# A change to a kernel

A Trainium2 kernel in raw Bass. Each change is traced through the code before it is run; then its result is given, and at the end why.

## The inputs

From the reference program:

~~~python
D_MODEL = 2048
BATCH = 1
SEQ = 128
DEPTH = 2
DEC_BATCH = 1
DEC_SEQ = 128
PAST_LEN = 128
GRID_W = 64
N_MIXERS = 2
NA_HEADS = 16
NA_HEAD_DIM = D_MODEL // NA_HEADS
WIN_ROWS_MAX = 8
WIN_COLS = 16
Q_COL_BLOCK = 16
K_COL_BAND = Q_COL_BLOCK + WIN_COLS
CTX_Q_BLOCK = 128
SSM_D_INNER = 2 * D_MODEL
SSM_HEAD_DIM = 64
SSM_HEADS = SSM_D_INNER // SSM_HEAD_DIM
SSM_GROUPS = 8
SSM_STATE = 128
SSM_CONV = 3
SSM_CHUNK = 128
SSM_CONV_DIM = SSM_D_INNER + 2 * SSM_GROUPS * SSM_STATE
SSM_IN_DIM = SSM_D_INNER + SSM_CONV_DIM + 2 * SSM_HEADS
D_FF = 4 * D_MODEL
NORM_EPS = 1e-6
NEG_INF = -1e30
kernel_name = "hybrid_na_ssd_prefix_dit_step"
_drawn_inputs = setup_inputs
def setup_inputs(seed: int = 0) -> dict:
    key = jax.random.key(seed)
    ks = iter(jax.random.split(key, 40))
    f32 = jnp.float32
    n_attn = (DEPTH + 1) // 2
    n_ssm = DEPTH // 2
    nrm = lambda shape, s: jax.random.normal(next(ks), shape, f32) * s
    gain = lambda shape: 1.0 + nrm(shape, 0.02)
    dt0 = jnp.exp(jax.random.uniform(next(ks), (n_ssm, 2, SSM_HEADS), f32, math.log(1e-3), math.log(1e-1)))
    return {
        "x_prompt": nrm((BATCH, SEQ, D_MODEL), 1.0),
        "x_sample": nrm((DEC_BATCH, DEC_SEQ, D_MODEL), 1.0),
        "cache_attn_k": nrm((DEC_BATCH, n_attn, PAST_LEN, NA_HEADS, NA_HEAD_DIM), 1.0),
        "cache_attn_v": nrm((DEC_BATCH, n_attn, PAST_LEN, NA_HEADS, NA_HEAD_DIM), 1.0),
        "state_ssm": nrm((DEC_BATCH, n_ssm, 2, SSM_HEADS, SSM_HEAD_DIM, SSM_STATE), 0.3),
        "c": nrm((DEC_BATCH, D_MODEL), 1.0),
        "c_ctx": nrm((D_MODEL,), 1.0),
        "mod_w": nrm((DEPTH, D_MODEL, 6 * D_MODEL), 0.5 * D_MODEL ** -0.5),
        "mod_b": nrm((DEPTH, 6 * D_MODEL), 0.02),
        "norm_mix": gain((DEPTH, D_MODEL)),
        "norm_mlp": gain((DEPTH, D_MODEL)),
        "mlp_w1": nrm((DEPTH, D_MODEL, D_FF), D_MODEL ** -0.5),
        "mlp_w2": nrm((DEPTH, D_FF, D_MODEL), D_FF ** -0.5),
        "na_wqkv": nrm((n_attn, D_MODEL, 3 * D_MODEL), D_MODEL ** -0.5),
        "na_wo": nrm((n_attn, D_MODEL, D_MODEL), D_MODEL ** -0.5),
        "na_rpb": nrm((n_attn, NA_HEADS, 2 * WIN_ROWS_MAX - 1, 2 * WIN_COLS - 1), 0.1),
        "ssm_w_in": nrm((n_ssm, D_MODEL, SSM_IN_DIM), D_MODEL ** -0.5),
        "ssm_conv_w": nrm((n_ssm, SSM_CONV, SSM_CONV_DIM), SSM_CONV ** -0.5),
        "ssm_conv_b": nrm((n_ssm, SSM_CONV_DIM), 0.02),
        "ssm_dt_bias": dt0 + jnp.log(-jnp.expm1(-dt0)),
        "ssm_a_log": jnp.log(jax.random.uniform(next(ks), (n_ssm, 2, SSM_HEADS), f32, 1.0, 16.0)),
        "ssm_d": 1.0 + nrm((n_ssm, 2, SSM_HEADS), 0.1),
        "ssm_norm": gain((n_ssm, SSM_D_INNER)),
        "ssm_w_out": nrm((n_ssm, SSM_D_INNER, D_MODEL), SSM_D_INNER ** -0.5),
        "final_norm": gain((D_MODEL,)),
    }
def setup_inputs(seed=0):
    import zlib
    import numpy as np
    out = dict(_drawn_inputs(seed))
    spreads = {}
    factors = {'norm_mlp': 4.452, 'na_rpb': 8.0, 'ssm_d': 4.258, 'ssm_norm': 8.0, 'final_norm': 2.85}
    for name, (base, spread) in spreads.items():
        noise = np.random.default_rng([zlib.crc32(name.encode()), seed]).standard_normal(out[name].shape)
        drawn = base * np.exp(spread * noise) if base else spread * noise
        out[name] = __import__('jax').numpy.asarray(drawn.astype(out[name].dtype))
    for name, factor in factors.items():
        out[name] = (out[name] * factor).astype(out[name].dtype)
    return out
~~~

## The kernel

This version passes the check below. Parts that the changes do not touch are left out, as marked.

~~~python
from contextlib import ExitStack
import numpy as np
import concourse.bass as bass
from concourse import mybir
F32 = mybir.dt.float32
F32R = mybir.dt.float32r
ALU = mybir.AluOpType
ACT = mybir.ActivationFunctionType
AX = mybir.AxisListType
P = 128
D = 2048
KT = D // P
SEQ = 128
TOK = 2 * SEQ
# ... lines 15 to 18 left out
DFF = 4 * D
D_INNER = 2 * D
SSM_HEADS = 64
SSM_GROUPS = 8
XT_TILES = D_INNER // P
XBC_TILES = XT_TILES + 2 * SSM_GROUPS
NORM_EPS = 1e-6
NEG = -1e30
CH_KT = 4
CH_N = 512
HALF = CH_KT // 2 * CH_N
RAW_SLOTS = 4
# ... lines 31 to 38 stand in the diff
def pat(s, k=0):
    chunks = []
    for typ in s:
        chunks.append((typ, k))
        k += typ == "L"
    return chunks
MIX = [("B", 0), ("dt", 0), ("C", 0), ("x", 0), ("x", 1), ("x", 2), ("B", 1), ("x", 3), ("C", 1), ("x", 4), ("z", 0),
       ("x", 5), ("z", 1), ("x", 6), ("z", 2), ("x", 7), ("z", 3), ("z", 4), ("z", 5), ("z", 6), ("z", 7)]
SCAN0 = 5
DT0 = 2
HALVES = 2 * SSM_GROUPS
CONVS = [m for m in MIX if m[0] not in ("z", "dt")]
AFTER_NORM = ("up0_0", "mix", "up1_0")
INTO_NORM = ("wo", "down0_3", "wout", "down1_3")
def mix_tile(kind, i):
    return 4 * i + {"x": 0, "z": 0, "B": XT_TILES, "C": XT_TILES + SSM_GROUPS, "dt": XBC_TILES}[kind]
def mix_col(kind, i):
    return (0 if kind == "z" else D_INNER) + mix_tile(kind, i) * P
class Phase:
    def __init__(self, name, kind, groups, w=None, k0=0, c0=0, operand=None, width=CH_N, **more):
        self.name, self.kind, self.groups, self.n = name, kind, groups, len(groups)
        self.w, self.k0, self.c0, self.operand, self.width = w, k0, c0, operand, width
        self.more = more
        self.has_l = any(t == "L" for t, _ in groups[0])
    def col0(self, rep):
        return mix_col(*MIX[rep]) if self.kind == "mix" else (rep % 8 if self.kind == "q" else rep) * self.width
    def wid(self, rep):
        return P if self.kind == "mix" and MIX[rep][0] == "dt" else self.width
    def l_at(self, rep):
        return [c for c, (t, _) in enumerate(self.groups[rep]) if t == "L"]
def layout(ins):
    (mod_w, w1, w2, wqkv, wo, w_in, w_out) = (ins[k] for k in (
        "mod_w", "mlp_w1", "mlp_w2", "na_wqkv", "na_wo", "ssm_w_in", "ssm_w_out"))
    ph = [Phase("mod", "mod", [pat("MMMM")] * 2)]
    quarters = [pat("L" + m, k) for k in range(4) for m in (("MM",) * 4 + ("M",) * 4 if k < 3 else ("M",) * 4 + ("",) * 4)]
    ph.append(Phase("q", "q", quarters, w=wqkv[0], c0=0, operand="HL"))
    mixed, plain = pat("MLMLMLML"), pat("LLLL")
# ... lines 76 to 88 stand in the diff
    for p in ph:
        p.T0, p.G0, p.t0 = t, g, []
        for chunks in p.groups:
            p.t0.append(t)
            t += len(chunks)
        g += p.n if p.has_l else 0
    return ph
def chunk_source(ins, p, rep, typ, q, m):
    if typ == "M":
        layer, g = MODS[m // 4]
        view = ins["mod_w"][layer].rearrange("(t p) n -> p t n", p=P)
        return view[:, 4 * (m % 4):4 * (m % 4) + 4, bass.ds(g * CH_N, CH_N)]
    view = p.w.rearrange("(t p) n -> p t n", p=P)
    return view[:, p.k0 + 4 * q:p.k0 + 4 * q + 4, bass.ds(p.c0 + p.col0(rep), p.wid(rep))]
def program(nc, ins, outs):
    ph = layout(ins)
    by_name = {p.name: p for p in ph}
    where = [(p, r, c) for p in ph for r in range(p.n) for c in range(len(p.groups[r]))]
    typ_of = [p.groups[r][c][0] for p, r, c in where]
    N_CHUNKS = len(where)
    nth = [typ_of[:T].count(typ_of[T]) for T in range(N_CHUNKS)]
    l_chunks = [T for T in range(N_CHUNKS) if typ_of[T] == "L"]
    assert typ_of.count("M") == 4 * len(MODS)
    def l_done(T):
        return 4 * sum(t == "L" for t in typ_of[:T])
    def by_block(p, rep, c):
        ls = p.l_at(rep)
        first = c == ls[0] and len(ls) == len(p.groups[rep]) and (rep or p.name not in AFTER_NORM)
        return c == ls[-1] or first or p.wid(rep) < CH_N
    def read_count(T, u):
        return 4 * nth[T] + 4 if by_block(*where[T]) else 4 * nth[T] + 2 * (u + 1)
    DL = nth[by_name["up0_0"].t0[1] + by_name["up0_0"].l_at(1)[0]]
    D0 = DL + 3
    def pieces_behind(i):
        return range(piece_at(i - D0), piece_at(i - D0 + 1)) if i >= D0 else range(0)
    def l_of_piece(k):
        return next(i for i in range(D0, len(l_chunks)) if k in pieces_behind(i))
    place_of, last_in, turn = [], [], 0
    seen = {}
    for T in l_chunks:
        p, rep, c = where[T]
        j = p.l_at(rep).index(c)
        if p.name in AFTER_NORM and rep == 0 and j < 2:
            at = 2 + j
        else:
            at, turn = turn, 1 - turn
# ... lines 135 to 142 stand in the diff
                if t == "M" and nth[p.t0[rep] + c] % 4 == 3]
    ctx = ExitStack()
    with ctx:
        base = (nc.sbuf_base + 31) // 32 * 32
        arena = ctx.enter_context(nc.sbuf_tensor("arena", [P, (nc.sbuf_usable_end - base - 64) // 4], F32))
        place = [base]
        def sb(name, shape, dt=F32, offset=None):
            at = place[0] if offset is None else offset
            size = 4
            for s in shape[1:]:
                size *= s
            if offset is None:
# ... lines 155 to 165 left out
        HL = sb("HL", [P, KT, 2 * TOK], F32R)
# ... lines 167 to 171 left out
        PAR = sb("PAR", [P, 5, P])
# ... lines 173 to 193 left out
        x_tok = sb("x_tok", [P, 2, D], offset=at_R)
# ... lines 195 to 204 left out
        ck = sb("ck", [P, D], offset=at_HL)
        cv = sb("cv", [P, D], offset=at_HL + 8192)
        v_tok = sb("v_tok", [P, 2, D], offset=at_HL + 16384)
        k_tok = sb("k_tok", [P, D], offset=at_R + 32768)
# ... lines 209 to 226 left out
        y_tok = sb("y_tok", [P, 2, D], offset=at_R)
# ... lines 228 to 231 left out
        STAT, MCOL, MROW = bank[5], bank[6], (bank[7], bank[4])
# ... lines 233 to 261 left out
        sq_sum, res_step = sem("sq_sum"), sem("res_step")
# ... lines 263 to 272 left out
        conv_step = sem("conv_step")
        bc_in = [[sem(f"bc_in{r}{d}") for d in range(2)] for r in range(2)]
        fx_t, ea_used = sem("fx_t"), sem("ea_used")
        ea_in = sem("ea_in")
        seg_a, dec_ready, mm_ready = (sem(n) for n in ("seg_a", "dec_ready", "mm_ready"))
        ea_ready, unit_pe, st_pe, st_sb = (sem(n) for n in ("ea_ready", "unit_pe", "st_pe", "st_sb"))
        st_done = [sem(f"st_done{d}") for d in range(2)]
        z_silu, ssq_step, ssq_sum = (sem(n) for n in ("z_silu", "ssq_step", "ssq_sum"))
        yo_pe, y_sb = sem("yo_pe"), sem("y_sb")
        ysq, ysq_pe, y_root, y_hi, y_op = (sem(n) for n in ("ysq", "ysq_pe", "y_root", "y_hi", "y_op"))
        xg_v, xg_a, f_t, f_sb, f_done = (sem(n) for n in ("xg_v", "xg_a", "f_t", "f_sb", "f_done"))
        y_v, y_a = sem("y_v"), sem("y_a")
# ... lines 285 to 291 stand in the diff
        def finished(rep):
            return {0: None, 1: None, DT0: 0}.get(rep, rep - 1)
        def conv_index(kind, i):
            return CONVS.index((kind, i)) + 1
        def l_T(p, rep, j):
            return p.t0[rep] + p.l_at(rep)[j]
        def norm_next(p, rep):
            return p.name in INTO_NORM and rep == p.n - 1
        def split_ahead(k, rep):
            p = ph[k]
            if rep + 1 < p.n:
                return l_T(p, rep + 1, 0) if p.has_l else None
            return l_T(ph[k + 1], 0, 0) if k + 1 < len(ph) else None
# ... lines 305 to 308 left out
        def _(sp):
# ... lines 310 to 327 left out
            for d in range(4 * len(MODS_D)):
                at = DL + 1 if d < 2 else l_of_piece(4 * (d - 2) + 3) + 3
                d_loads.setdefault(at, []).append(d)
            for T in range(N_CHUNKS):
                p, rep, c = where[T]
                typ, q = p.groups[rep][c]
                if T >= RAW_SLOTS:
                    if typ_of[T - RAW_SLOTS] == "L":
                        sp.wait_ge(lo_ready, 2 * (nth[T - RAW_SLOTS] + 1))
                    else:
                        sp.wait_ge(m_read, nth[T - RAW_SLOTS] + 1)
                n = p.wid(rep) if typ == "L" else CH_N
                dst = raw[:, T % RAW_SLOTS, 0:CH_KT * n].rearrange("p (t n) -> p t n", t=CH_KT)
                sp.dma_start(dst, chunk_source(ins, p, rep, typ, q, nth[T])).then_inc(raw_in[T % RAW_SLOTS], 16)
                if typ == "L" and nth[T] in d_loads:
                    for d in d_loads[nth[T]]:
# ... lines 344 to 347 left out
                        layer, g = MODS_D[d // 4]
                        view = ins["mod_w"][layer].rearrange("(t p) n -> p t n", p=P)
# ... lines 350 to 352 left out
                if p.kind == "mix" and h >= 0:
# ... lines 354 to 360 left out
            store_y(0, slice(0, D // 2))
            sp.wait_ge(y_a, 1)
            store_y(1, slice(0, D // 2))
            for part in range(2):
                sp.wait_ge(y_v, part + 2)
                sp.wait_ge(y_a, part + 2)
                for r in range(2):
                    store_y(r, slice(D // 2 + part * D // 4, D // 2 + (part + 1) * D // 4))
            sp.wait_ge(f_done, 96)
        @block.gpsimd
        def _(pool):
# ... lines 372 to 381 left out
            for s, parts in enumerate(row_sets):
                for a, r0, n in parts:
                    pool.dma_start(rows[r0:r0 + n, s, :], as_rows(a)).then_inc(rin, 16)
            pool.wait_ge(w_read, l_done(by_name["q"].t0[26]))
# ... lines 386 to 417 left out
            def store_state(g, d):
                pool.wait_ge(st_sb, 2 * g + d + 1)
                pool.dma_start(new_state[d, :, 4 * g:4 * g + 4, :], s_out[d]).then_inc(st_done[d], 16)
# ... lines 421 to 432 left out
            for rep in range(SCAN0 + 1, len(MIX) + 1):
                g = (rep - SCAN0) // 2
                if (rep - SCAN0) % 2:
                    store_state(g, 0)
                    store_state(g, 1)
                    if g + 1 < SSM_GROUPS:
                        load_states(g + 1)
                kind, i = MIX[rep - 1]
                if kind == "z":
                    add_squares(rep, i)
            pool.wait_ge(st_done[0], 16 * SSM_GROUPS)
            pool.wait_ge(st_done[1], 16 * SSM_GROUPS)
        @block.scalar
        def _(act):
# ... lines 447 to 451 left out
            def split(T):
                p, rep, c = where[T]
                n, k = CH_KT // 2 * p.wid(rep), nth[T]
                for u in range(2):
                    if u == 0:
                        act.wait_ge(raw_in[T % RAW_SLOTS], 16 * (T // RAW_SLOTS + 1))
                    if last_in[k] is not None:
                        act.wait_ge(w_read, read_count(last_in[k], u))
                    nc.scalar.activation(HI[place_of[k]][:, u * n:(u + 1) * n], raw[:, T % RAW_SLOTS, u * n:(u + 1) * n],
# ... lines 461 to 465 left out
            def square(b, p):
# ... lines 467 to 472 left out
                if p.name == "down1_3":
# ... lines 474 to 480 left out
            def phase(k, beside=None):
                p = ph[k]
                for rep in range(p.n):
                    for mg in rows_behind(p, rep, 0):
                        copy_rows(mg)
                    for j in range(1, len(p.l_at(rep))):
                        if rep or p.name not in AFTER_NORM:
                            split(l_T(p, rep, j))
                        for mg in rows_behind(p, rep, j):
                            copy_rows(mg)
# ... lines 491 to 495 left out
                        if j == 3 and p.name == "down1_3" and rep == 3:
# ... lines 497 to 503 left out
                    if norm_next(p, rep) and nxt is not None and early(ph[k + 1]) == 2:
                        split(l_T(ph[k + 1], 0, 1))
                    if beside:
                        beside(rep, len(p.l_at(rep)) - 1)
                    if p.name == "down1_3" and rep == 3:
                        y_part(3)
                    gi, width = p.G0 + rep, p.wid(rep)
                    for b in range(width // P):
                        act.wait_ge(w_read, 4 * nth[l_T(p, rep, -1)] + (b + 1 if width == CH_N else 4))
                        if width < CH_N:
                            nc.scalar.activation(dts[:, 1, :], bank[0][:, TOK:2 * TOK], ACT.Copy).then_inc(evac, 4)
                            continue
                        if gi:
                            act.wait_ge(group_out, gi)
                        g_sq = squares_before(p, rep)
                        if g_sq is not None:
                            act.wait_ge(ssq_sum, g_sq + 1)
                        nc.scalar.activation(U[:, b, :], bank[b][:, TOK:2 * TOK], ACT.Copy).then_inc(evac, 1)
                        if norm_next(p, rep) and b:
                            square(b - 1, p)
                    if norm_next(p, rep):
                        square(3, p)
            def copy_rows(mg):
                act.wait_ge(m_read, 4 * mg + 4)
                if mg:
                    act.wait_ge(m_cols, mg)
                nc.scalar.activation(m_rows[:, :], MROW[mg % 2][:, :], ACT.Copy).then_inc(m_rows_in, 1)
            def squares_before(p, rep):
                before = rep - 1 if p.kind == "mix" else len(MIX) - 1 if p.name == "wout" and rep == 0 else -1
                return MIX[before][1] if before >= 0 and MIX[before][0] == "z" else None
            norms = [0]
            def norm(layer, shift, p):
                k = norms[0]
                norms[0] += 1
                act.wait_ge(stat_ready, k + 1)
                nc.scalar.activation(r_tok, STAT[:, 0:2], ACT.Sqrt, scale=1.0 / D, bias=col[:, 3:4]).then_inc(rms_root, 1)
                for t in range(4):
                    if t >= early(p):
                        split(l_T(p, 0, t))
                    for u in range(2):
                        act.wait_ge(xr_ready, 5 + 5 * k + (u + 1 if t == 0 else t + 2))
                        tiles = slice(4 * t + 2 * u, 4 * t + 2 * u + 2)
                        for j in range(4 * t + 2 * u, 4 * t + 2 * u + 2):
                            for r in range(2):
                                c = slice(r * SEQ, (r + 1) * SEQ)
                                to = HL[:, j, c] if t == 0 else SQ[:, j, c]
                                i = nc.scalar.activation(to, SQ[:, j, c], ACT.Identity, scale=modA[:, j, r:r + 1],
                                                         bias=modv[:, layer, shift + j, r:r + 1])
                        if t:
                            link(i)
                            i = nc.scalar.activation(HL[:, tiles, 0:TOK], SQ[:, tiles, :], ACT.Copy)
                        i.then_inc(oper_hi, 1)
            def load_sqrt_table():
                nc.scalar.activation(col[:, 4:5], one[:, 0:1], ACT.Sqrt)
            def first_operand(k):
                act.wait_ge(mod_ready, k + 1)
                if k == 0:
                    for u in range(2):
                        act.wait_ge(xr_ready, u + 1)
                        for j in range(2 * u, 2 * u + 2):
                            for r in range(2):
                                c = slice(r * SEQ, (r + 1) * SEQ)
                                i = nc.scalar.activation(HL[:, j, c], SQ0[:, j, c], ACT.Identity, scale=modA[:, j, r:r + 1],
# ... lines 567 to 576 left out
                nc.scalar.activation(HL[:, 4 * k:4 * k + 4, 0:TOK], SQ0[:, 4 * k:4 * k + 4, :], ACT.Copy).then_inc(oper_hi, 1)
# ... lines 578 to 590 left out
            for r in range(2):
                i = nc.scalar.activation(junk[:, r * D:(r + 1) * D], x_tok[:, r, :], ACT.Square,
                                         accum_out=rbc[:, 2 + r:3 + r])
            link(i)
            nc.scalar.activation(r_tok, rbc[:, 2:4], ACT.Sqrt, scale=1.0 / D, bias=col[:, 3:4]).then_inc(rms_root, 1)
            copy_rows(0)
            copy_rows(1)
            split(l_T(ph[1], 0, 0))
            first_operand(0)
            q_phase = ph[1]
            for rep in range(32):
                k, g = rep // 8, rep % 8
                for mg in rows_done(q_phase, rep):
                    copy_rows(mg)
# ... lines 605 to 649 left out
            norm(0, 3 * KT, ph[4])
            for k in range(4, 12):
                phase(k)
            norm(1, 0, mix)
            def dt_part(rep, c):
                R = lambda j: dts[:, j, :]
                if (rep, c) == (0, 0):
                    act.wait_ge(bank_free, 4 * (mix.G0 + DT0 + 1))
# ... lines 658 to 690 left out
            def state_copies(g):
                for d in range(2):
                    act.wait_ge(st_pe, 2 * g + d + 1)
                    if g:
                        act.wait_ge(st_done[d], 16 * g)
# ... lines 696 to 702 left out
            def y_high(g):
                dst = (HL, HID)[g // 4]
                if g < 4:
                    act.wait_ge(w_read, l_done(mix_T(len(MIX) - 1, g) + 1))
                else:
                    act.wait_ge(unit_pe, 2 * HALVES)
                    act.wait_ge(yo_pe, 2 * SSM_GROUPS)
                act.wait_ge(group_out, mix.G0 + MIX.index(("z", g)) + 1)
# ... lines 711 to 714 left out
            def beside(rep, c):
# ... lines 716 to 720 left out
                kind, i = (None, 0) if finished(rep) is None else MIX[finished(rep)]
                gi = mix.G0 + rep - 1
# ... lines 723 to 744 left out
                elif c == 3 and kind in ("x", "B", "C"):
                    act.wait_ge(group_out, mix.G0 + rep)
                    t = mix_tile(kind, i)
                    nc.scalar.activation(ROOM[:, t:t + 4, :], ROOM[:, t:t + 4, :], ACT.Silu).then_inc(silu_out, 1)
                if rep == len(MIX) - 1 and c >= 1:
                    y_high(c - 1)
            def beside_wout(rep, c):
                if rep:
                    return
                if c < 3:
                    beside(len(MIX), c)
# ... lines 756 to 763 left out
            norm(1, 3 * KT, ph[14])
# ... lines 765 to 767 left out
            nc.scalar.activation(r_tok, STAT[:, 0:2], ACT.Sqrt, scale=1.0 / D, bias=col[:, 3:4]).then_inc(rms_root, 1)
            act.wait_ge(xr_ready, 21)
            nc.scalar.activation(y_tok[:, 1, 0:D // 2], y_tok[:, 1, 0:D // 2], ACT.Copy,
# ... lines 771 to 779 left out
        def _(dve):
# ... lines 781 to 786 left out
            def split(T):
                p, rep, c = where[T]
                n, k = CH_KT // 2 * p.wid(rep), nth[T]
                for u in range(2):
                    dve.wait_ge(hi_ready, 2 * k + u + 1)
                    s = slice(u * n, (u + 1) * n)
                    nc.vector.tensor_tensor(LO[place_of[k]][:, s], raw[:, T % RAW_SLOTS, s], HI[place_of[k]][:, s],
# ... lines 794 to 796 left out
                for gd in range(len(MODS_D)):
# ... lines 798 to 813 left out
            def own_bias(gd):
                dve.wait_ge(d_cols, gd + 1)
                layer, g = MODS_D[gd]
                bias = PAR[:, layer, 4 * g:4 * g + 4].unsqueeze(2).to_broadcast([P, 4, 2])
                link(nc.vector.tensor_tensor(modv[:, layer, 4 * g:4 * g + 4, :], DCOL.rearrange("p (b v) -> p b v", b=4),
                                             bias, ALU.add))
            E2_STEPS = {"w1": 2}
            def phase(k, beside=None):
                p = ph[k]
# ... lines 823 to 825 left out
                def finish(rep):
# ... lines 827 to 843 left out
                    elif p.kind == "w1":
# ... lines 845 to 855 left out
                def residual(rep, b):
                    layer, gate = p.more["layer"], p.more["gate"]
                    for r in range(2):
                        xt = X[:, 4 * rep + b, r * SEQ:(r + 1) * SEQ]
                        gt = modv[:, layer, gate + 4 * rep + b, r:r + 1]
# ... lines 861 to 867 left out
                def sum_squares(rep):
# ... lines 869 to 871 left out
                    if rep == 3:
                        nc.vector.tensor_tensor(SQ[:, 0:2, :], SQ[:, 0:2, :], SQ[:, 2:4, :], ALU.add).then_inc(sq_sum, 1)
# ... lines 874 to 877 left out
                for rep in range(p.n):
                    ls = p.l_at(rep)
                    for j in range(1, len(ls)):
                        if j == early(p) and rep:
                            if p.kind != "mix":
                                finish(rep - 1)
                            for mg in rows_done(p, rep - 1):
                                mod_bias(mg)
                        if rep or p.name not in AFTER_NORM:
# ... lines 887 to 889 left out
                        if j == 3 and p.name in INTO_NORM and rep >= 2:
                            sum_squares(rep)
                            if p.name == "down1_3":
# ... lines 893 to 897 left out
                    if norm_next(p, rep) and nxt is not None and early(ph[k + 1]) == 2:
                        split(l_T(ph[k + 1], 0, 1))
# ... lines 900 to 903 left out
                    elif beside:
                        beside(rep, len(ls) - 1)
                    gi, width = p.G0 + rep, p.wid(rep)
                    for b in range(width // P):
# ... lines 908 to 913 left out
                        if norm_next(p, rep):
                            finish_block(rep, b)
                            if b == 1:
                                for mg in rows_done(p, rep):
                                    mod_bias(mg)
                                scales(p)
                    if rep == p.n - 1 and not norm_next(p, rep):
                        if p.kind != "mix":
                            finish(rep)
                        if p.kind != "q":
                            for mg in rows_done(p, rep):
                                mod_bias(mg)
            def mod_bias(mg):
                dve.wait_ge(m_cols, mg + 1)
                layer, g = MODS[mg]
                bias = PAR[:, layer, 4 * g:4 * g + 4].unsqueeze(2).to_broadcast([P, 4, 2])
                out = modv[:, layer, 4 * g:4 * g + 4, :]
                strips = MCOL[:, :].rearrange("p (b s c) -> p b c s", b=4, s=4)[:, :, 0:2, :]
                link(nc.vector.reduce_sum(out, strips, AX.X))
                nc.vector.tensor_tensor(out, out, bias, ALU.add).then_inc(mod_out, 1)
            norms = [0]
            def scales(p):
                if p.name == "down1_3":
                    return
                layer, scale, gain = {"wo": (0, 4 * KT, PAR[:, 2, 96:112]), "down0_3": (1, KT, PAR[:, 1, 112:128]),
                                      "wout": (1, 4 * KT, PAR[:, 2, 112:128])}[p.name]
                if (layer, scale // 4 + 3) in MODS:
                    dve.wait_ge(mod_out, 2 + MODS.index((layer, scale // 4 + 3)))
                g = gain.unsqueeze(2).to_broadcast([P, KT, 2])
                link(nc.vector.scalar_tensor_tensor(modA[:, :, :], modv[:, layer, scale:scale + KT, :], 1.0, g,
# ... lines 944 to 947 left out
            def first_value(SQ, layer, shift, u, ready):
                dve.wait_ge(xr_ready, ready + u + 1)
                for j in range(2 * u, 2 * u + 2):
                    for r in range(2):
                        c = slice(r * SEQ, (r + 1) * SEQ)
                        i = nc.vector.tensor_scalar(U[:, j, c], SQ[:, j, c], modA[:, j, r:r + 1],
                                                    modv[:, layer, shift + j, r:r + 1], ALU.mult, ALU.add)
                link(i)
            def norm(layer, shift, p):
                k = norms[0]
                norms[0] += 1
                dve.wait_ge(rms_root, k + 2)
                nc.vector.reciprocal(r_tok, r_tok).then_inc(root_inv, 1)
                dve.wait_ge(root_all, k + 2)
                def times_r(j, n):
                    times_root(SQ, j, n)
                def value(u):
                    first_value(SQ, layer, shift, u, 5 + 5 * k)
                def low(t, u):
                    dve.wait_ge(oper_hi, 5 + 8 * k + 2 * t + u + 1)
                    tiles = slice(4 * t + 2 * u, 4 * t + 2 * u + 2)
                    v = U[:, 2 * u:2 * u + 2, :] if t == 0 else SQ[:, tiles, :]
                    nc.vector.tensor_tensor(HL[:, tiles, TOK:2 * TOK], v, HL[:, tiles, 0:TOK],
                                            ALU.subtract).then_inc(oper, 1)
                times_r(0, 2)
                times_r(2, 2)
                value(0)
                low(0, 0)
                times_r(4, 4)
                value(1)
                low(0, 1)
                if early(p) == 1:
                    split(l_T(p, 0, 1))
                low(1, 0)
                times_r(8, 4)
                low(1, 1)
                split(l_T(p, 0, 2))
                times_r(12, 4)
                low(2, 0)
                low(2, 1)
                split(l_T(p, 0, 3))
                low(3, 0)
                low(3, 1)
# ... lines 991 to 1007 left out
            def scale_ready(k):
                dve.wait_ge(mod_out, 2 + MODS.index((0, 4 + k)))
# ... lines 1010 to 1012 left out
            def first_low(k):
                dve.wait_ge(oper_hi, k + 2)
                s = slice(4 * k, 4 * k + 4)
                nc.vector.tensor_tensor(HL[:, s, TOK:2 * TOK], SQ0[:, s, :], HL[:, s, 0:TOK], ALU.subtract).then_inc(oper, 1)
# ... lines 1017 to 1024 left out
            for u in range(2):
# ... lines 1026 to 1028 left out
                nc.vector.tensor_tensor(HL[:, tiles, TOK:2 * TOK], U[:, tiles, :], HL[:, tiles, 0:TOK],
                                        ALU.subtract).then_inc(oper, 1)
                if u == 0:
                    split(l_T(ph[1], 0, 0))
            def beside_q(rep, c):
                k, g = rep // 8, rep % 8
                for mg in rows_done(ph[1], rep):
                    mod_bias(mg)
                    if MODS[mg][1] == 5 + k:
# ... lines 1038 to 1081 left out
            norm(0, 3 * KT, ph[4])
            for k in range(4, 12):
                phase(k)
            norm(1, 0, mix)
# ... lines 1086 to 1110 left out
            def conv(rep):
                kind, m = MIX[rep]
                gi, t0, n = mix.G0 + rep, mix_tile(kind, m), conv_index(kind, m)
                dve.wait_ge(bank_free, 4 * (gi + 2))
                def par(s, r0, b):
                    return PAR[:, s, r0 + t0 + b:r0 + t0 + b + 1]
                for b in range(4):
                    i = nc.vector.tensor_scalar(ROOM[:, t0 + b, :], U[:, b, :], par(2, 48, b), par(3, 48, b),
# ... lines 1119 to 1121 left out
                for b in range(4):
                    o = ROOM[:, t0 + b, :].rearrange("p (r t) -> p r t", r=2)
# ... lines 1124 to 1128 left out
                for b in range(4):
                    o = ROOM[:, t0 + b, :].rearrange("p (r t) -> p r t", r=2)
# ... lines 1131 to 1188 left out
            def y_low(g):
                dst = (HL, HID)[g // 4]
# ... lines 1191 to 1196 left out
            def beside(rep, c):
# ... lines 1198 to 1201 left out
                kind, m = (None, 0) if finished(rep) is None else MIX[finished(rep)]
# ... lines 1203 to 1212 left out
                if rep == len(MIX) - 1 and c >= 1:
                    y_low(c - 1)
            def beside_wout(rep, c):
                if rep:
                    return
                if c < 2:
                    beside(len(MIX), c)
# ... lines 1220 to 1226 left out
            norm(1, 3 * KT, ph[14])
# ... lines 1228 to 1233 left out
            nc.vector.tensor_scalar(y_tok[:, 0, 0:D // 2], y_tok[:, 0, 0:D // 2], r_tok[:, 0:1], None,
# ... lines 1235 to 1239 left out
                                                last_bank(j).rearrange("p (t g d) -> p t g d", t=2, g=2)[:, :, r, :],
                                                r_tok[:, r:r + 1], None, ALU.mult)
                i.then_inc(y_v, 1)
        @block.tensor
        def _(pe):
            def phase(k, ready, beside=None):
                p = ph[k]
                A = {"HL": (HL, HL), "HID": (HID, HID), "YY": (HL, HID), None: None}[p.operand]
                for s in range(p.n):
                    ls = p.l_at(s)
                    nb = p.wid(s) // P
                    chunks = list(enumerate(p.groups[s]))
# ... lines 1252 to 1258 stand in the diff
                                own_columns(gd)
                        at = place_of[nth[T]]
                        n = p.wid(s)
                        block_order = by_block(p, s, c)
                        halves = s == 0 and (p.name in AFTER_NORM and not block_order or p.kind == "q")
                        if not halves:
                            sem_, value = ready(q)
                            pe.wait_ge(sem_, value)
                        def products(b, kts):
                            for kt in kts:
                                hi = HI[at][:, kt * n + b * P:kt * n + (b + 1) * P]
                                lo = LO[at][:, kt * n + b * P:kt * n + (b + 1) * P]
                                first, last = c == ls[0] and kt == 0, c == ls[-1] and kt == 3
# ... lines 1272 to 1278 left out
                        def bank_wait(b):
                            if c == ls[0]:
                                pe.wait_ge(bank_free, 4 * (p.G0 + s) + b + 1)
                        if block_order:
                            for b in range(nb):
                                bank_wait(b)
                                if b == 0:
                                    for u in range(2):
                                        pe.wait_ge(lo_ready, 2 * nth[T] + u + 1)
                                        if halves:
                                            sem_, value = ready(q, u)
                                            pe.wait_ge(sem_, value)
                                        if u == 0:
                                            products(b, (0, 1))
# ... lines 1293 to 1298 stand in the diff
                                if halves:
                                    sem_, value = ready(q, u)
                                    pe.wait_ge(sem_, value)
                                for b in range(nb):
                                    if u == 0:
                                        bank_wait(b)
                                    i = products(b, (2 * u, 2 * u + 1))
                                i.then_inc(w_read, 2)
                        if beside:
                            beside(s, q)
            def own_columns(gd):
                pe.wait_ge(d_step, 16 * (gd + 1))
                for b in range(4):
# ... lines 1312 to 1317 left out
            def strips(T):
                m, mg = nth[T], nth[T] // 4
                pe.wait_ge(raw_in[T % RAW_SLOTS], 16 * (T // RAW_SLOTS + 1))
                if m % 4 == 0 and mg >= 2:
                    pe.wait_ge(m_rows_in, mg - 1)
                for kt in range(CH_KT):
                    at = 2 * (4 * (m % 4) + kt)
                    i = nc.tensor.matmul(MROW[mg % 2][32 * kt:32 * kt + 32, :], cond_w[:, at:at + 32],
                                         raw[:, T % RAW_SLOTS, kt * CH_N:(kt + 1) * CH_N],
                                         start=m % 4 == 0, stop=m % 4 == 3)
                i.then_inc(m_read, 1)
                if m % 4 == 1:
                    combine()
                read[0] = m + 1
            def combine():
                if combined[0] == read[0] // 4:
                    return
                mg = combined[0]
                combined[0] += 1
                pe.wait_ge(m_rows_in, mg + 1)
                pe.wait_ge(mod_out, mg + 1)
# ... lines 1339 to 1341 left out
            norms = [0]
            ones = one[:, 0:1].to_broadcast([P, P])
            def spread_root(k):
                pe.wait_ge(root_inv, k + 1)
                for r in range(2):
                    i = nc.tensor.matmul(RALL[:, r * SEQ:(r + 1) * SEQ], r_tok[:, r:r + 1].to_broadcast([P, P]), ident[:, :],
                                         start=True, stop=True)
                i.then_inc(root_all, 1)
            def mean_square(k, j):
                if j >= 12:
                    pe.wait_ge(sq_ready, 7 * k + 3 + j - 11)
                for r in range(2):
                    i = nc.tensor.matmul(STAT[:, r:r + 1], SQ[:, j, r * SEQ:(r + 1) * SEQ], one[:, 0:1],
# ... lines 1355 to 1367 stand in the diff
                    pe.wait_ge(f_sb, j - 2)
                turn(bank[(6, 7, 4)[j % 3]], j).then_inc(f_t, 1)
            def turn(to, j):
                for t in range(2):
                    i = turn_tile(to, 2 * j + t)
                return i
            def turn_tile(to, t):
                for r in range(2):
                    i = nc.tensor.transpose(to[:, (2 * (t % 2) + r) * P:(2 * (t % 2) + r + 1) * P],
                                            XG[:, t, r * SEQ:(r + 1) * SEQ], ident[:, :])
                return i
            def beside_last(s, q):
# ... lines 1380 to 1387 left out
            def last_norm():
                pe.wait_ge(sq_sum, 4)
                for j in (0, 1, 12, 13, 14, 15):
                    mean_square(3, j)
                    if j >= 12:
                        b = j - 12
                        pe.wait_ge(xg_a, b + 1)
                        if b % 2 == 0:
                            pe.wait_ge(bank_free, 4 * G_END["down1_3"] + b // 2 + 1)
# ... lines 1397 to 1403 left out
            strips(0)
            strips(1)
# ... lines 1406 to 1417 left out
            strips(2)
            strips(3)
# ... lines 1420 to 1427 left out
            for T in range(4, 8):
                strips(T)
# ... lines 1430 to 1478 left out
                nc.tensor.matmul(O[:, 128:256], v_tok[:, 1, hs], probT[:, h % 2, 128:256], start=True, stop=False)
                nc.tensor.matmul(O[:, 128:256], cv[:, hs], probT[:, h % 2, 256:384], start=False, stop=True).then_inc(o_ready, 1)
            pe.wait_ge(mod_out, rows_done(by_name["v"], 3)[0] + 2)
            p_ckT(0)
            p_ckT(1)
            for s in range(HEADS + 3):
                if s < HEADS:
                    p_scores(s)
                if s + 2 < HEADS:
                    p_ckT(s + 2)
                if 2 <= s < HEADS + 2:
                    p_probT(s - 2)
# ... lines 1491 to 1497 stand in the diff
                    phase(k0 + 2 * q_, lambda q, u=1, b=base_op[0]: (oper, b + 2 * q + u + 1))
# ... lines 1499 to 1505 stand in the diff
                    pe.wait_ge(gin, 96)
                    for n in range(2):
                        for r in range(2):
                            i = nc.tensor.transpose(bank[4][:, (2 * n + r) * P:(2 * n + r + 1) * P],
                                                    dts[:, 7 + n, r * SEQ:(r + 1) * SEQ], ident[:, :])
                    i.then_inc(dt_t, 1)
                elif (rep, c) == (1, 1):
                    pe.wait_ge(dt_p, 1)
                    for r in range(2):
                        for d in range(2):
                            i = nc.tensor.matmul(bank[5][64 * d:64 * d + 64, r * SEQ:(r + 1) * SEQ],
                                                 dts[:, 9, r * P + 64 * d:r * P + 64 * d + 64], tri[:, d, :],
# ... lines 1518 to 1525 left out
            def views(g):
                return ROOM[:, XT_TILES + g, :], ROOM[:, XT_TILES + SSM_GROUPS + g, :]
# ... lines 1528 to 1586 left out
                if h < 0:
                    return
                if c == 0:
                    scan_front(h)
                if c == 1 and h % 2:
                    old_state(h // 2, 1)
                if c == 3:
                    scan_back(h)
            def beside_wout(rep, c):
                if rep == 0 and c == 5:
                    pe.wait_ge(ssq_sum, SSM_GROUPS)
                    pe.wait_ge(y_sb, HALVES)
# ... lines 1599 to 1605 stand in the diff
_INS = ["x_prompt", "x_sample", "cache_attn_k", "cache_attn_v", "state_ssm", "c", "c_ctx", "mod_w", "mod_b",
        "norm_mix", "norm_mlp", "mlp_w1", "mlp_w2", "na_wqkv", "na_wo", "na_rpb", "ssm_w_in", "ssm_conv_w",
        "ssm_conv_b", "ssm_dt_bias", "ssm_a_log", "ssm_d", "ssm_norm", "ssm_w_out", "final_norm"]
_OUTS = [("y_prompt", (1, 128, 2048)), ("y_sample", (1, 128, 2048)), ("new_k", (1, 1, 128, 16, 128)),
         ("new_v", (1, 1, 128, 16, 128)), ("new_state", (1, 1, 2, 64, 64, 128))]
def constants():
    c = np.zeros((P, 7, P), np.float32)
    t = np.arange(P)
    c[:, 0] = np.eye(P)
    c[:, 1] = t[:, None] <= t[None, :]
    c[:, 2] = t[:, None] >= t[None, :]
    qc, kc = t[:, None] % GRID_W, t[None, :] % GRID_W
# ... lines 1618 to 1624 left out
def kernel(**inputs):
# ... lines 1626 to 1632 left out
    ins = {name[3:]: nc.dram_tensor(name, a.shape, _mybir.dt.from_np(a.dtype), kind="ExternalInput").ap()
# ... lines 1634 to 1638 left out
    return tuple(r.results[0][f"out_{name}"] for name, _ in _OUTS)
~~~

## The check

Each version is built for the chip and then run in the instruction-level simulator with its race detector on. The run must end, and the outputs must be finite and agree with the reference within bounds. A version can fail by a data race, a semaphore race, a deadlock, NaN or inf, wrong values, a read of memory that it has not written, or a refusal by the build. The simulator fills memory that was never written with NaN and refuses most reads of bytes that still belong to an earlier tile.

## Change 1, to the kernel above

~~~diff
--- before.py
+++ after.py
@@ -31,8 +31,8 @@
 MOD_BLOCKS = 6 * KT
 N_QUARTERS = DFF // D
 MODS = ([(0, 0), (0, 4)] + [(0, g) for k in range(3) for g in (k + 1, 5 + k, 8 + k)] + [(0, g) for g in range(11, 24)]
-        + [(1, g) for g in range(15)])
-MODS_D = [(1, g) for g in range(15, 24)]
+        + [(1, g) for g in range(14)] + [(1, 23)])
+MODS_D = [(1, g) for g in range(14, 23)]
 PIECES = 16 * len(MODS_D)
 def piece_at(i):
     return min(PIECES, 4 * max(i, 0) // 3)
@@ -76,13 +76,18 @@
     ph.append(Phase("v", "v", [mixed] * 4, w=wqkv[0], c0=2 * D, operand="HL"))
     ph.append(Phase("wo", "res", [mixed] * 4, w=wo[0], operand="HID", layer=0, gate=2 * KT))
     fewer = [pat("MLMLMLL"), pat("MLLMLL")] * 2
+    fewest = [pat("MLLMLL")] * 2 + [pat("MLLLL")] * 2
+    gap_first = {"up0_0": pat("LMMLMMLL"), "mix": pat("LLMMMMLL"), "up1_0": pat("LLMMMMLL")}
     for layer in range(2):
         if layer == 1:
-            ph.append(Phase("mix", "mix", [plain] * len(MIX), w=w_in[0], c0=0, operand="HL"))
+            ph.append(Phase("mix", "mix", [gap_first["mix"]] + [plain] * (len(MIX) - 1), w=w_in[0], c0=0, operand="HL"))
             ph.append(Phase("wout", "res", [pat("L" * 8)] * 4, w=w_out[0], operand="YY", layer=1, gate=2 * KT))
         for quarter in range(N_QUARTERS):
-            ph.append(Phase(f"up{layer}_{quarter}", "w1", [plain] * 4 if layer else fewer if quarter else [mixed] * 4,
-                            w=w1[layer], c0=quarter * D, operand="HL"))
+            if quarter == 0:
+                groups = [gap_first[f"up{layer}_0"]] + (fewer[:3] if layer == 0 else [plain] * 3)
+            else:
+                groups = [plain] * 4 if layer else fewer if quarter < 3 else fewest
+            ph.append(Phase(f"up{layer}_{quarter}", "w1", groups, w=w1[layer], c0=quarter * D, operand="HL"))
             ph.append(Phase(f"down{layer}_{quarter}", "res", fewer if layer == 0 and quarter < 3 else [plain] * 4,
                             w=w2[layer], k0=quarter * KT, operand="HID", layer=layer, gate=5 * KT))
     t = g = 0
@@ -135,8 +140,12 @@
         place_of.append(at)
         last_in.append(seen.get(at))
         seen[at] = T
+    def in_gap(p, rep):
+        return rep == 0 and p.name in AFTER_NORM
     def rows_behind(p, rep, j):
         done = [c for c, (t, _) in enumerate(p.groups[rep]) if t == "M" and nth[p.t0[rep] + c] % 4 == 3]
+        if in_gap(p, rep):
+            return rows_done(p, rep) if j == 0 else []
         return [nth[p.t0[rep] + c] // 4 for c in done if sum(t == "L" for t, _ in p.groups[rep][:c]) == j]
     def rows_done(p, rep):
         return [nth[p.t0[rep] + c] // 4 for c, (t, _) in enumerate(p.groups[rep])
@@ -285,7 +294,7 @@
         G_END = {p.name: p.G0 + p.n for p in ph if p.has_l}
         block = ctx.enter_context(nc.Block())
         def early(p):
-            return 1 if len(p.l_at(0)) < len(p.groups[0]) else 2
+            return 1 if len(p.l_at(1)) < len(p.groups[1]) else 2
         mix, wout = by_name["mix"], by_name["wout"]
         def mix_T(rep, c):
             return mix.t0[rep] + c
@@ -1252,7 +1261,8 @@
                     for c, (typ, q) in chunks[1:] + chunks[:1] if p.kind == "q" else chunks:
                         T = p.t0[s] + c
                         if typ == "M":
-                            strips(T)
+                            if not in_gap(p, s):
+                                strips(T)
                             continue
                         for gd in range(len(MODS_D)):
                             if nth[T] == l_of_piece(16 * gd + 15) + 2:
@@ -1293,6 +1303,10 @@
                                 products(b, (2, 3) if b == 0 else range(4)).then_inc(w_read, 4 // nb)
                                 if b == 1:
                                     combine()
+                                    if norm_next(p, s) and p.name != "down1_3":
+                                        pe.wait_ge(sq_sum, norms[0] + 1)
+                                        mean_square(norms[0], 0)
+                                        mean_square(norms[0], 1)
                         else:
                             for u in range(2):
                                 pe.wait_ge(lo_ready, 2 * nth[T] + u + 1)
@@ -1355,13 +1369,18 @@
                                          start=j == 0 and r == 0, stop=j == 15, skip_group_check=True)
                 if j == 15:
                     i.then_inc(stat_ready, 1)
-            def norm():
+            def norm(p):
                 k = norms[0]
                 norms[0] += 1
-                pe.wait_ge(sq_sum, k + 1)
-                for j in (0, 1, 12, 13, 14, 15):
+                m = [p.t0[0] + c for c, (typ, q) in enumerate(p.groups[0]) if typ == "M"]
+                strips(m[0])
+                for j in range(12, 16):
                     mean_square(k, j)
+                if p.name != "up0_0":
+                    strips(m[1])
                 spread_root(k + 1)
+                for T in m[1 if p.name == "up0_0" else 2:]:
+                    strips(T)
             def y_turn(j):
                 pe.wait_ge(xg_v, j // 2 + 1)
                 if j >= 3:
@@ -1491,7 +1510,7 @@
                 if s >= 3:
                     p_out(s - 3)
             phase(3, lambda q: (oper, 5 + 4 * (q + 1)))
-            norm()
+            norm(ph[4])
             base_op = [21]
             def mlp(k0):
                 for q_ in range(N_QUARTERS):
@@ -1499,7 +1518,7 @@
                     phase(k0 + 2 * q_ + 1, lambda q, g=ph[k0 + 2 * q_].G0: (group_out, g + q + 1),
                           beside_last if ph[k0 + 2 * q_ + 1].name == "down1_3" else None)
             mlp(4)
-            norm()
+            norm(mix)
             def dt_part(rep, c):
                 if (rep, c) == (0, 3):
                     pe.wait_ge(dt_v, 2)
@@ -1599,7 +1618,7 @@
                     nc.tensor.matmul(STAT[:, 0:TOK], ones, ssq[:, :], start=True, stop=True).then_inc(ysq_pe, 1)
             phase(12, lambda q, u=1: (oper, 29 + 2 * q + u + 1), beside)
             phase(13, lambda q: (y_op, q + 1), beside_wout)
-            norm()
+            norm(ph[14])
             base_op[0] = 37
             mlp(14)
             last_norm()
~~~

### Trace

1. The diff, hunk by hunk.
 - `MODS`/`MODS_D`: (1,14) moves to the D list and (1,23) moves to the end of `MODS`.
 - `layout`: new group strings for `up0_0`, `mix`, `up1_0` and `up0_3`.
 - `in_gap` is added, and `rows_behind` returns all rows at j = 0 in a gap.
 - `early` looks at group 1 in place of group 0.
 - PE `phase`: skips `strips` in a gap.
 - PE `phase`, block order: after `combine()` at `b == 1`, adds a wait on `sq_sum` and `mean_square` 0 and 1 into `STAT` (bank 5).
 - `norm(p)`: drops the `sq_sum` wait and j = 0, 1, and adds `strips` for the gap's M chunks (banks 7 and 4).
 - Three call sites pass the phase.

2. Do the M chunks still total 4 * 39? `MODS` has 2 + 9 + 13 + 14 + 1 = 39, so the assert wants 156. Up to the end of `wo`: mod 8, q 3 * 12 + 4 = 40, v 16, wo 16, which is 80. `up0_0` has 4 + 3 + 2 + 3 = 12. `up0_1` and `up0_2` have 20. `up0_3` has 2 + 2 + 1 + 1 = 6. `down0_0..2` have 30. `mix` and `up1_0` have 4 each. The sum is 80 + 76 = 156. Each changed group still has four L, so L indices, `DL` and `D0` do not move. The assert holds.

3. Are modulation columns ready in time? After `up0_3`, m = 148, so mg 0..36 are complete, which is (1,0)..(1,12). `mix` carries mg 37 = (1,13), and `up1_0` carries mg 38 = (1,23). `scales` for `down0_3` waits for (1,7), index 31, which is present. The 144 D pieces run behind 108 L chunks from `D0 = DL + 3`; layer 0 has 12 + 112 = 124 L chunks from `DL`, so the nine D groups end inside layer 0 and (1,14) is early enough. (1,23) is first needed as gate tiles 12..15 in `down1_0` rep 3; `mod_bias(38)` runs in `up1_0` rep 1. This closes.

4. Does the first gap run? `up0_0` rep 0 is `LMMLMMLL`: L at T0, T0+3, T0+6, T0+7, and M at T0+1, +2, +4, +5. `norm` reads m80 (T0+1), takes the squares, spreads the root, then reads m81, m82, m83. The load of T0+4 waits for the split of T0, which is made ahead at the end of `wo`. The load of T0+5 waits for m80, which `strips(m[0])` supplies. m80 wants `m_rows_in` at 19, that is copies 0..18 made; bank 7 was last mg 18's. `copy_rows(20)` comes at j = 0 of phase 4, after ACT's norm, and PE's `combine` for it comes at the last L. No cycle is seen there. The lines that place `RALL` and `m_rows` are left out.

5. Does the early `mean_square` work at the end of `wo`? PE adds `pe.wait_ge(sq_sum, norms[0] + 1)`, value 1. `wo` rep 3 is `MLMLMLML`, so `first` needs `len(ls) == len(p.groups[rep])`, 4 against 8: false. Only the last L is in block order. DVE posts `sq_sum` in `sum_squares(3)` at j == 3, after the split of that last L. PE, at b = 1 of the last L, has finished the three L chunks before it, so the splits could go through. This instance can be met.

6. Is the new block reached only in the last chunk elsewhere? It stands under `if block_order:` and `if b == 1:`, with the guard `norm_next(p, s) and p.name != "down1_3"` and nothing about `c`. `by_block` returns `c == ls[-1] or first or ...`, with `first = c == ls[0] and len(ls) == len(p.groups[rep]) and (rep or ...)`. `down0_3` has `[plain] * 4`, `LLLL`: at rep 3 and c = 0, 4 == 4 and rep is 3, so `first` is true. The block is therefore reached at c = 0 too. The same holds for `wout` rep 3, `"L" * 8`.

7. What does PE wait for at `down0_3` rep 3, c = 0, b = 1? `norms[0]` is 1 by then, since `norm(ph[4])` ran, so the wait is for `sq_sum` at 2. The printed increment is in `sum_squares` under `if rep == 3`, one per phase into a norm, in agreement with `last_norm` waiting for 4 over the four phases. `wo` gave the first. The second comes from `down0_3` rep 3, where DVE calls `sum_squares(rep)` only at `j == 3`.

8. Can DVE reach j == 3 while PE is held there? Let n be `nth` of the j = 0 chunk. Splits alternate between places 0 and 1 by `at, turn = turn, 1 - turn`, since `down0_3` is not in `AFTER_NORM`. So j = 2 takes the place of j = 0, and `last_in` for it is the T of j = 0. ACT's split of j = 2 does `act.wait_ge(w_read, read_count(last_in[k], u))`, and for a by-block chunk `read_count` is `4 * nth[T] + 4`, so 4n + 4 for both halves.

 PE in block order posts 1 per block (`4 // nb`, nb = 4). At the new wait, b = 0 and b = 1 have posted, so `w_read` is at most 4n + 2. Blocks 2 and 3 stand behind the wait on PE's own queue.

9. Could DVE pass j = 2 without ACT? DVE's split does `dve.wait_ge(hi_ready, 2 * k + u + 1)`, which ACT's split of that chunk posts. The three lines after `if rep or p.name not in AFTER_NORM:` in DVE's phase are left out; the matching ACT line is `split(l_T(p, rep, j))`, and PE needs `lo_ready` for every L chunk, so DVE splits j = 2 there before the j == 3 branch. The cycle is: PE at b = 1 waits for `sq_sum` 2; DVE must first split j = 2; that needs ACT's `hi_ready`; ACT needs `w_read` 4n + 4; and that needs PE's blocks 2 and 3. Could an increment from another engine break it? `w_read` is posted by PE alone in the printed lines. No printed line breaks it.

10. Remaining places. `mix`: mg 37 goes to bank 4, and `dt_part` writes bank 4 by transposes after `pe.wait_ge(dt_v, 2)`. PE's `combine` in `mix` rep 0's last chunk waits for `m_rows_in` 38, so ACT's copy of bank 4 precedes any later write. `early(mix)` reads group 1, all L, giving 2, as before. Had the run come past step 9, the products for j = 0, 1 would also be added to `STAT` by two passes, the first of them restarting it at j = 0; that is secondary.

11. Weighing. The count, the columns and the first gap hold. The held wait of steps 6 to 9 does not depend on timing: PE is blocked inside the first chunk of `down0_3` rep 3, on a sum that comes only after that chunk is entirely read. It should be met before the `mix` gap. The forecast is a hang of PE, ACT and DVE on one another.

Verdict before the run: it deadlocks (chance of passing: 4 in 100).

### Result

The version deadlocked.

~~~text
DeadlockException: Deadlock detected!
simulate(): machine quiescent with 55 timeline(s) still parked — deadlock:
  core 0 I-1511: parked on SemWait { wait: SyncWait { sync_type: semaphore, id: 160, ant_name: Some("dt_p"), wait_mode: sem_ge_imm, wait_value: Some(2), wait_reg: None }, receive_overhead_ns: 8 }
  core 0 I-20048: parked on SemWait { wait: SyncWait { sync_type: semaphore, id: 140, ant_name: Some("sq_sum"), wait_mode: sem_ge_imm, wait_value: Some(2), wait_reg: None }, receive_overhead_ns: 29 }
  core 0 I-3825: parked on SemWait { wait: SyncWait { sync_type: semaphore, id: 106, ant_name: Some("w_read"), wait_mode: sem_ge_imm, w
~~~

## Trying a fix

Steps 6 to 9 found this fault. I-20048's `sq_sum` wait for 2 is the PE wait added under `b == 1`; I-3825's `w_read` line is cut before its value and fits the ACT wait there. A repair must admit only the chunk `c == ls[-1]`.

~~~diff
--- before.py
+++ after.py
@@ -1304,5 +1304,5 @@
                                 if b == 1:
                                     combine()
-                                    if norm_next(p, s) and p.name != "down1_3":
+                                    if c == ls[-1] and norm_next(p, s) and p.name != "down1_3":
                                         pe.wait_ge(sq_sum, norms[0] + 1)
                                         mean_square(norms[0], 0)
~~~

At the last L chunk, DVE's `sum_squares(3)` depends only on chunks that PE has already read, so `sq_sum` 2 and then 3 arrive, and each norm sums tiles 0 and 1 once. The deadlock hid the gaps in `mix` and `up1_0`: `strips` there needs `cond_w`, `m_rows` and banks 4, 6 and 7 undisturbed, and their placement is partly left out. That is the main risk; the printed counts close. Chance of passing: 77 in 100.

The patched version failed with a data race.

~~~text
RaceCondition: Single-core race (core 0)
WRITE(m_rows_65) without proper synchronization with prior op READ(m_rows_65) that updates st_done0 to 128, but this WRITE only waited on st_done0 >= 112. The prior op is SDMA packets on SWDGE queue 0 (qPoolDynamic) engines 0,1,2,3,4,5,6,7,8,9,10,11,12,13,14,15 (#56 on engine 0).
Prior Instruction I-1605 :  PL DMACopy wait:S[st_sb]>=15 out=[dt.float32@out_new_state_set+458752:[[128, 128], [16384, 4], [1, 128]]] in=[dt.float32@m_rows_65_set:[[512, 128], [128, 4], [1, 128]]] queue=qPoolDynamic mode=Copy oob_is_err=True cce_op=AluOpType.bypass single_packet=False ant_dge_precooked=False  update:S[st_done0]+=16
Current Instruction I-5489 : ACT Activation wait:S[m_cols]>=38 out=[dt.float32@m_rows_65_set:[[512, 128], [1, 512]]] in=[dt.float32@bank7_set:[[512, 128], [1, 512]], 0, 1, 0] func=ActivationFunctionType.Copy  update:S[m_rows_in]++1
~~~

### A second try, on top of the first

The deadlock is gone; this race lay behind it. I-1605 is `store_state(7, 0)`: it waits for `st_sb` 15, which is 2 * 7 + 0 + 1, and its DMA reads `s_out[0]`, which the message shows on the bytes of `m_rows_65_set`. I-5489 is ACT's `copy_rows(38)`: it waits for `m_cols` 38 and rewrites those bytes from bank 7. ACT's last wait on `st_done[0]` is 16 * 7 = 112, in `state_copies(7)`, which covers the stores of groups 0 to 6. The eighth raises it to 128. The new `up1_0` group string and (1,23) at the end of `MODS` put `copy_rows(38)` behind the scan. A repair must wait for 16 * `SSM_GROUPS` there. Row 37 is copied in `mix` rep 0, before the scan, and must not wait so.

~~~diff
--- before.py
+++ after.py
@@ -537,4 +537,6 @@
                 if mg:
                     act.wait_ge(m_cols, mg)
+                if mg == len(MODS) - 1:
+                    act.wait_ge(st_done[0], 16 * SSM_GROUPS)
                 nc.scalar.activation(m_rows[:, :], MROW[mg % 2][:, :], ACT.Copy).then_inc(m_rows_in, 1)
             def squares_before(p, rep):
~~~

With the wait for 128, the eighth store has read `m_rows` before ACT writes it. Pool issues that store during the scan, and it needs nothing from `up1_0`, so the wait closes no cycle. The second direction's store reads `s_out[1]`, which the message does not place on `m_rows`. What is left is a silent overlay, for instance of `cond_w`, which `strips` reads again in `up1_0`; its placement is left out, so that could still give wrong values. Chance of passing: 77 in 100.

The patched version passed the check.

The runs bear out both diagnoses: the deadlock went with the first patch and the race with the second, whose version passed, though not on a chip. The patch cures both faults and keeps the whole change; the second wait holds ACT's queue at row 38's copy until the last first-direction state store has completed. The second try also names (1,23) as putting that copy behind the scan, but the group strings alone do so: `MODS` has 39 entries before and after, and its order only decides which columns row 38 carries. The overlay of `cond_w` feared in the last forecast was a guess at left-out lines; the pass shows no wrong values from it.

## Why change 1 failed

The rule for the deadlock comes from the code: a wait may not stand ahead, on its own queue, of increments that its producer needs. The earlier kernel waited for `sq_sum` in `norm()`, after the whole phase, when every block had been posted.

A chip would hang as well, since no timing satisfies such waits; the Trainium skill's page on debugging hangs names them as a usual cause.

The rule for the race: bytes that a DMA still reads may be overwritten only by a write ordered after that read; here a wait, direct or through another engine, on the DMA's own completion count gives that order. An earlier count covers only the earlier stores. Before the change, the M chunks ended in `up0_3`, so each row copy came before the scan and its state stores. On a chip nothing else printed holds ACT back until the store has read its source, so `new_state` could receive modulation rows.

The trace in hindsight. The forecast was right. Step 6 decided it, by asking which chunks satisfy `by_block`; steps 7 and 8 then give the awaited value and the shortfall.

Step 10 is false in one place: it says of two passes over `STAT`, "the first of them restarting it at j = 0". `start=j == 0 and r == 0` restarts in both passes, so the second would discard the first's products. The patched version makes one pass.

Step 10 also passed over the row copy of mg 38, which the change moves into `up1_0`, after the scan. It checked bank 4 but not the SBUF bytes that the copy writes. The lines that place `m_rows` are left out, so the overlay could not be read from the code; the second run showed it.

Step 9 rested on left-out DVE split lines, and step 4 on the left-out placement of `RALL` and `m_rows`. The result bears out step 9's cycle. It also shows that `wo` and the first gap of step 4 were passed, since PE was already waiting for the second `sq_sum`; the patched version keeps that gap unchanged.

To carry over. When a wait is moved into a branch, list every case that takes the branch. For each, check that the semaphore awaited does not need increments that the same queue posts only later. When a write is moved to a later phase, check also which buffers share its bytes by then, and see that the write is ordered after their last access.
